# A change to a kernel

A Trainium2 kernel in raw Bass. Each change is traced through the code before it is run; then its result is given, and at the end why.

## The inputs

From the reference program:

~~~python
D_MODEL = 1024
BATCH = 1
SEQ = 1024
DEPTH = 1
CTX_LEN = 256
GRID_W = 64
D_MIX = D_MODEL
W_A = D_MIX // 4
W_B = D_MIX // 4
W_C = D_MIX // 4
W_D = D_MIX - W_A - W_B - W_C
MLSTM_HEADS = 4
MLSTM_HD = W_A // MLSTM_HEADS
MLSTM_CHUNK = 64
SGU_GROUPS = 4
SGU_GD = W_B // SGU_GROUPS
SGU_CHUNK = 128
CONV_WIDTH = 31
CONV_PAD = CONV_WIDTH // 2
S5_P = 16
S5_GROUPS = W_D // S5_P
S5_N = 64
D_FF = -(-8 * D_MODEL // (3 * 256)) * 256
ALPHA = (2 * DEPTH) ** 0.25
BETA = (8 * DEPTH) ** -0.25
LN_EPS = 1e-5
OFF_B = 4 * W_A + 4 * MLSTM_HEADS
OFF_C = OFF_B + 2 * W_B
OFF_D = OFF_C + 2 * W_C
P_IN = OFF_D + W_D
_first_inputs = first_inputs
_narrow_inputs = first_inputs
EPS = 1e-6
CONV_WIDTH_2 = 4
MIX_WIDTH = 2 * D_MODEL
ATT_HEAD_DIM = 64
ATT_WIDTH = MIX_WIDTH // 4
ATT_HEADS = ATT_WIDTH // ATT_HEAD_DIM
Q_BLOCK = 128
SSD_HEAD_DIM = 64
SSD_WIDTH = MIX_WIDTH // 2
SSD_HEADS = SSD_WIDTH // SSD_HEAD_DIM
SSD_GROUPS = 2
SSD_STATE = 128
SSD_CHUNK = 128
DT_MIN = 0.001
def setup_inputs(seed=0):
    out = dict(first_inputs(seed))
    for name, value in second_inputs(seed + 1).items():
        if name != "x":
            out[name + "_2"] = value
    return out
def setup_inputs(seed=0):
    import zlib
    import numpy as np
    out = dict(_drawn_inputs(seed))
    spreads = {}
    factors = {'s5_glu_b': 8.0,
     'norm_g_2': 6.458,
     'q_norm_g_2': 8.0,
     'k_norm_g_2': 8.0,
     'forget_b_2': 8.0,
     'ssd_conv_b_2': 64.0,
     'ssd_dt_bias_2': 2.919,
     'ssd_d_2': 200.0,
     'ssd_norm_g_2': 47.361,
     'lru_conv_b_2': 8.0,
     'lru_w_a_2': 6.585,
     'lru_b_a_2': 200.0,
     'lru_w_x_2': 3.319,
     'lru_b_x_2': 64.0}
    for name, (base, spread) in spreads.items():
        noise = np.random.default_rng([zlib.crc32(name.encode()), seed]).standard_normal(out[name].shape)
        drawn = base * np.exp(spread * noise) if base else spread * noise
        out[name] = jnp.asarray(drawn.astype(out[name].dtype))
    for name, factor in factors.items():
        out[name] = (out[name] * factor).astype(out[name].dtype)
    return out
~~~

## The kernel

This version passes the check below. Parts that the changes do not touch are left out, as marked.

~~~python
import math
from contextlib import ExitStack, contextmanager
import concourse.bass as bass
from concourse import mybir
P = 128
F32 = mybir.dt.float32
ALU = mybir.AluOpType
ACT = mybir.ActivationFunctionType
AX = mybir.AxisListType.X
PSB = 512
D = 1024
KT = D // P
T = 1024
NT = T // P
HALF = 512
TC = 256
# ... lines 17 to 58 left out
class Arena:
    def __init__(self, tensor, size):
        self.t, self.size, self.work = tensor, size, None
    def view(self, at, *shape, parts=P):
        n = math.prod(shape)
        assert at + n <= self.size, (at, shape)
        if at < X0:
            assert at + n <= X0
            v = self.t[0:parts, at:at + n]
        else:
            v = self.work[0:parts, at - X0:at - X0 + n]
        if len(shape) == 2:
            v = v.rearrange("p (a b) -> p a b", b=shape[1])
        elif len(shape) == 3:
            v = v.rearrange("p (a b c) -> p a b c", b=shape[1], c=shape[2])
        return v
# ... lines 75 to 97 left out
BASE = 2048
assert M_SMALL + 384 <= BASE
TILE8 = KT * T
H0 = BASE
X0 = H0 + TILE8
C0 = X0 + TILE8
Z0 = C0 + KT * TC
Z_TILES = 12
KC0 = Z0 + Z_TILES * T
# ... lines 107 to 161 left out
def rounded(nc, S, name, at, *shape):
    return nc.alloc_sbuf_tensor_at(name, [P, *shape], FR, offset=S.base + 4 * at)
def psum(nc, ctx, name, *shape):
    return ctx.enter_context(nc.psum_tensor(name, [P, *shape], F32))
def col(S, name, i=0, n=1, parts=slice(0, P)):
    at, _ = COL[name]
    return S.cols[parts, at + i:at + i + n]
MOD_N = 6 * D // HALF
MOD_H = 2 * D // HALF
def stage_constants(nc, I, S):
    with memory(S) as ctx:
        s = semaphores(nc, S, ctx, "c", "memset masks rows x0 x1 cin turned x_out h_out cols silu dve")
        m = semaphores(nc, S, ctx, "ca", "w0 w1 w2 w3 w4 w5 w6 w7 done rowc rowd turned zero pick")
        A = S.arena
        xtok = A.view(Z0, NT, D)
        ctok = A.view(Z0 + NT * D, NTC, D)
        rows = A.view(Z0 + 10 * D, 3, P)
        HK = KT // 2
        ring = [A.view(Z0 + 11 * D + i * HK * HALF, HK, HALF) for i in range(2 * MOD_H)]
        M_ROWS = 66
        mod_rows = [A.view(Z0 + 28 * D + i * HALF, HALF) for i in range(2)]
        pick = A.view(Z0 + 29 * D, 2)
# ... lines 184 to 363 left out
def log1p_tail(step, nc, e, ln, w, out_t):
# ... lines 365 to 370 left out
    step(nc.vector.tensor_tensor(w, w, ln, ALU.subtract))
# ... lines 372 to 374 left out
def stage_mlstm(nc, I, S):
    A = S.arena
# ... lines 377 to 389 left out
    z = Z0 + 6 * T
    CS = A.view(z, NT * 2, 2 * V1).rearrange("p (i a) (d v) -> p i a d v", a=2, d=2)
    z += NT * 4 * V1
    assert z <= Z0 + 10 * T
# ... lines 394 to 396 left out
    order = [NT, NT + 1] + list(range(NT))
# ... lines 398 to 403 left out
    with memory(S) as ctx:
# ... lines 405 to 409 left out
        with block_of(nc, S) as block:
# ... lines 411 to 498 left out
            def _(pool):
                for n, i in enumerate(order):
# ... lines 501 to 650 left out
def complex_times(step, nc, out, a, b, tmp):
# ... lines 652 to 654 left out
    step(nc.vector.tensor_tensor(o_re, o_re, tmp, ALU.subtract))
# ... lines 656 to 658 left out
def s5_views(S):
    A = S.arena
# ... lines 661 to 673 left out
    V.wv = [A.view(Z0 + i * 2048, DT, S5L * S5P) for i in range(2)]
    V.T = [A.view(SV0, S5G, P), A.view(X0 + V.N_CA, S5G, P)]
# ... lines 676 to 682 left out
    V.ca_back = Z0 + 6 * T
# ... lines 684 to 689 left out
def stage_front(nc, I, S):
    V = s5_views(S)
    A = S.arena
    DT, NS = 2 * KT, S5CC + S5C
    w = I["w_in"].rearrange("l (k p) n -> p (l k) n", p=P)
    tiles = [8, 9, 10, 11, 6, 7, 4, 5, 2, 3, 0, 1]
# ... lines 696 to 737 left out
    acc = A.view(Z0 + 8 * T, 2, T)
# ... lines 739 to 745 left out
    z = Z0 + 11 * T
# ... lines 747 to 749 left out
    wide = A.view(Z0 + 10 * T, DT, 64)
    N = NT + NTC
    z = WR0 + 4 * T
    bias = A.view(Z0 + 11 * T + 256, 16)
# ... lines 754 to 763 left out
    max0 = A.view(Z0 + 10 * T, T)[0:8, :]
    with memory(S) as ctx:
# ... lines 766 to 780 left out
        with block_of(nc, S) as block:
            @block.sync
            def _(sp):
# ... lines 784 to 787 left out
                sp.dma_start(ring[1], w[:, :, first[tiles[1]]:first[tiles[1]] + P]).then_inc(loaded[1], 16)
# ... lines 789 to 1015 left out
            def _(act):
                act.dma_start(ring[0], w[:, :, first[tiles[0]]:first[tiles[0]] + P]).then_inc(loaded[0], 16)
# ... lines 1018 to 1020 left out
                for n in range(2, 4):
                    act.dma_start(ring[n], w[:, :, first[tiles[n]]:first[tiles[n]] + P]).then_inc(loaded[n], 16)
# ... lines 1023 to 1031 left out
                for n, m in enumerate(tiles):
# ... lines 1033 to 1035 left out
                    if n + 4 < Z_TILES:
                        f = first[tiles[n + 4]]
# ... lines 1038 to 1095 left out
            def _(dve):
                step = Chain(dve, p.dve)
                def rate_powers():
# ... lines 1099 to 1104 left out
                    for k, quarter in ((k1, 0.0), (k2, 0.25)):
                        step(nc.vector.tensor_scalar(w1, y, 1.0 / TWO_PI, quarter, ALU.mult, ALU.add))
# ... lines 1107 to 1111 left out
                        if quarter:
# ... lines 1113 to 1263 left out
                def gating_norm():
# ... lines 1265 to 1276 left out
                    for i in range(NT):
                        o = nc.vector.tensor_scalar(S.sv[:, i, :], S.sv[:, i, :], mv[:, i, 0:1], var[:, i:i + 1],
                                                    ALU.subtract, ALU.mult)
# ... lines 1280 to 1286 left out
                def gate_logs():
# ... lines 1288 to 1298 left out
                    nc.vector.tensor_tensor(lf, fg, gx, ALU.subtract).then_inc(q.lf, 1)
                    dve.wait_ge(q.sums, 1)
                    for d in range(2):
                        heads = slice(4 * d, 4 * d + 4)
                        nc.vector.tensor_tensor(S.a[:, 0:NT, heads], kinds[:, 0:NT, d, 0, :], b_sum[:, 0:NT, heads],
                                                ALU.subtract).then_inc(q.a, 1)
# ... lines 1305 to 1330 left out
                def gate_weights():
# ... lines 1332 to 1341 left out
                    for d in range(2):
                        heads = slice(4 * d, 4 * d + 4)
                        here, after = mb[:, d:d + NT, heads], mb[:, 1 - d:1 - d + NT, heads]
                        nc.vector.tensor_tensor(lu[:, 0:NT, heads], S.a[:, 0:NT, heads], after, ALU.subtract)
                        nc.vector.tensor_tensor(lu[:, NT:, heads], S.a[:, NT:, heads],
                                                mb[:, NT * d:NT * d + 1, heads].broadcast_to([P, NTC, 4]), ALU.subtract)
                        nc.vector.tensor_tensor(l_in[:, :, heads], l_in[:, :, heads], here, ALU.add)
                        o = nc.vector.tensor_tensor(ldec[:, :, heads], here, after, ALU.subtract)
# ... lines 1350 to 1385 left out
def stage_s5(nc, I, S):
    V = s5_views(S)
    A = S.arena
# ... lines 1389 to 1395 left out
    g = [A.view(Z0 + 10 * T + 512 + i * 2 * NS, 2, NS) for i in range(2)]
    w = [A.view(Z0 + 10 * T + 512 + (2 + i) * 2 * NS, 2, NS) for i in range(2)]
# ... lines 1398 to 1402 left out
    rows = [A.view(H0 + 6 * T + i * HALF, HALF) for i in range(2)]
    pick = A.view(H0 + 7 * T, 2)
    gw = A.view(H0 + 7 * T + 16, 2, W_MIX)
# ... lines 1406 to 1411 left out
    with memory(S) as ctx:
        s = semaphores(nc, S, ctx, "s6", "back back2 gw dve v read out gelu turned2 ys table glu sig zeros m_hi m_lo")
# ... lines 1414 to 1418 left out
        with block_of(nc, S) as block:
            @block.sync
            def _(sp):
# ... lines 1422 to 1429 left out
                sp.dma_start(wv1, S.spill[:, V.N_CA:V.N_CA + 4 * T].rearrange("p (r n) -> p r n", r=2)[:, :, T:2 * T])\
                    .then_inc(s.back, 16)
# ... lines 1432 to 1443 left out
            def _(pe):
# ... lines 1445 to 1462 left out
                def inputs(n):
                    if n >= 4:
                        pe.wait_ge(s.read, n - 3)
                    if n == KT:
                        pe.wait_ge(s.back, 16)
# ... lines 1468 to 1556 left out
            def _(dve):
                done = 0
                for n in range(0, DT, 2):
# ... lines 1560 to 1570 left out
                    for i in range(2):
                        dve.wait_ge(s.read, n + i + 1)
                        nc.vector.tensor_tensor(g[i][:, 0, :], g[i][:, 0, :], w[i][:, 1, :], ALU.subtract)
# ... lines 1574 to 1586 left out
                    for i in range(2):
                        dve.wait_ge(s.dve, done + 4 + i + 1)
                        nc.vector.tensor_tensor(st[:, 0, n + i, :], st[:, 0, n + i, :], w[i][:, 1, :], ALU.add)
                        c = nc.vector.tensor_tensor(st[:, 1, n + i, :], st[:, 1, n + i, :], w[i][:, 0, :], ALU.subtract)
# ... lines 1591 to 1598 left out
                for d in range(2):
                    dve.wait_ge(s.m_hi, d + 1)
                    nc.vector.tensor_tensor(M_parts[0:8, 4 * d + 2:4 * d + 4, :], S.M[d].rearrange("p (a b) -> p a b", b=HALF),
                                            f32(M_parts[0:8, 4 * d:4 * d + 2, :]), ALU.subtract).then_inc(s.m_lo, 1)
# ... lines 1603 to 1640 left out
def product_order():
    order = [(1, 0)]
    for p in range(1, EARLY):
        order += [(1, p), (2, p - 1)]
    order.append((2, EARLY - 1))
    for p in range(FT + 1):
        if p < FT:
            order.append((6, p))
        if p:
            order.append((4, p - 1))
        if p < FT:
            order.append((5, p))
        if p:
            order.append((3, p - 1))
        if EARLY <= p + 1 < FT:
            order.append((1, p + 1))
        if p < FT:
            order.append((7, p))
        if EARLY <= p + 1 < FT:
            order.append((2, p + 1))
    assert len(order) == PRODUCTS
    return order
def stage_back(nc, I, S):
# ... lines 1664 to 1666 left out
    y1_part = rounded(nc, S, "y1_part", X0 + 2 * TILE8, 2, KT, HALF)
# ... lines 1668 to 1670 left out
    t_part = {kind: rounded(nc, S, f"t{kind}_part", X0 + 4096 * i, 2, HK, HALF) for kind, i in at_of.items()}
# ... lines 1672 to 1675 left out
    ring = [[rounded(nc, S, f"a{i}_{n}", at, HK, P) for n, at in enumerate(ats)] for i, ats in enumerate(ring_at)]
# ... lines 1677 to 1684 left out
    w_part = [rounded(nc, S, f"b{i}_part", w0 + 2816 * i, 2, KT * P) for i in range(2)]
# ... lines 1686 to 1695 left out
    hid_part = [rounded(nc, S, f"hid{k}_part", at, 2, HALF) for k, at in enumerate(hid_at)]
# ... lines 1697 to 1737 left out
    with ExitStack() as ctx:
        s = semaphores(nc, S, ctx, "bk", "x0 x1 raw0 raw1 hi lo used y_hi y_lo out h_hi t h_lo x hid_hi hid_lo"
                                         " acc sums centered squared var root sqrt rs scaled final sent0 sent1 scaled2 hh rest"
                                         " gf ga g0 g1 u0 u1 sw h0 h1 t12 t3 t4 thi tlo q sg t1 t2 c22 c21 c12 sg2 hid1 hid2"
                                         " sa0 sa1 sa2 sa3 sb0 sb1 hr0 hr1 hr2 hr3 back back1 done last qa qb ge3 ge4 ge5 ge6 hraw")
# ... lines 1743 to 1760 left out
        with nc.Block() as block:
            @block.sync
            def _(sp):
# ... lines 1764 to 1856 left out
                for j in range(4 * PAIRS):
# ... lines 1858 to 1864 left out
                    if j == PAIRS - 2:
                        for i in range(2):
                            sp.wait_ge(stored2[i], 16 * PAIRS)
                        sp.dma_start(r[:, 0:HK, cut[0]], kept_r[:, 0:HK, cut[0]]).then_inc(s.back, 16)
                    if j == PAIRS:
                        sp.wait_ge(s.hid_lo, FT)
                        sp.wait_ge(s.back, 16)
                        sp.dma_start(r[:, HK:, cut[0]], kept_r[:, HK:, cut[0]]).then_inc(s.back, 16)
# ... lines 1873 to 1876 left out
            def _(pool):
# ... lines 1878 to 1906 left out
                def sum_2(p):
# ... lines 1908 to 1910 left out
                    pool.tensor_tensor(sums_w[:, 1, :, :], sums_w[:, 0, :, :], a11(p), ALU.subtract).then_inc(s.sw, 1)
                def sum_3(p):
                    if p:
                        pool.wait_ge(s.lo, split(7, p - 1))
                    pool.tensor_tensor(sums_w[:, 2, :, :], a11(p), up(p, 0), ALU.subtract).then_inc(s.sw, 1)
                def sum_4(p):
# ... lines 1917 to 1919 left out
                    pool.tensor_tensor(sums_w[:, 3, :, :], a12(p), sums_w[:, 1, :, :], ALU.subtract).then_inc(s.sw, 1)
# ... lines 1921 to 1946 left out
            def _(pe):
# ... lines 1948 to 2066 left out
                pe.wait_ge(s.last, 3)
# ... lines 2068 to 2078 left out
            def _(act):
# ... lines 2080 to 2196 left out
                def x(half, k):
                    if half == 0:
                        act.wait_ge(s.back, 16 * (k // HK + 1))
# ... lines 2200 to 2328 left out
            def _(dve):
                def y_lo(half, k):
                    dve.wait_ge(s.y_hi, KT * half + k + 1)
                    nc.vector.tensor_tensor(y_part[half][:, 1, k, :], S.yT[:, k, cut[half]],
                                            f32(y_part[half][:, 0, k, :]), ALU.subtract).then_inc(s.y_lo, 1)
                def lo(n, j):
                    dve.wait_ge(s.hi, n + 1)
                    nc.vector.tensor_tensor(w_part[j % 2][:, 1, :], w_raw[:, j % 2, 0:KT * P], f32(w_part[j % 2][:, 0, :]),
                                            ALU.subtract).then_inc(s.lo, 1)
                def lo_product(n):
                    kind, p = products[n]
                    dve.wait_ge(s.hi, FROM_A + n + 1)
                    nc.vector.tensor_tensor(ring[n % 4][1][:, :, :], raw_of(kind, p), f32(ring[n % 4][0][:, :, :]),
                                            ALU.subtract).then_inc(s.lo, 1)
                def lo_out(j):
                    dve.wait_ge(s.hi, FROM_B + j + 1)
                    nc.vector.tensor_tensor(halves_of(w_part[j % 2][:, 1, :]), raw_out(j),
                                            f32(halves_of(w_part[j % 2][:, 0, :])), ALU.subtract).then_inc(s.lo, 1)
# ... lines 2347 to 2359 left out
                def add_last(k):
                    dve.wait_ge(s.out, 3 * KT + k + 1)
                    if k > 1:
                        dve.wait_ge(s.last, k - 1)
                    else:
                        dve.wait_ge(s.sa1, 16 * 6)
                    nc.vector.tensor_tensor(acc_last, r[:, 0, cut[1]] if k == 1 else acc_last, r[:, k, cut[1]], ALU.add)\
                        .then_inc(s.last, 1)
# ... lines 2368 to 2408 left out
                def h_lo(k):
                    kind, i = (1 if k < HK else 2), k % HK
                    dve.wait_ge(s.h_hi, k + 1)
                    nc.vector.tensor_tensor(t_part[kind][:, 1, i, :], t_raw[kind][:, i, :], f32(t_part[kind][:, 0, i, :]),
                                            ALU.subtract).then_inc(s.h_lo, 1)
                def t_sums(i):
                    dve.wait_ge(s.h0, i + 1)
                    dve.wait_ge(s.h1, 2 * i + 1)
                    nc.vector.tensor_tensor(t_raw[5][:, i, :], t_raw[7][:, i, :], r[:, i, cut[0]], ALU.subtract)\
# ... lines 2418 to 2420 left out
                    nc.vector.tensor_tensor(t_raw[6][:, i, :], t_raw[3][:, i, :], t_raw[5][:, i, :], ALU.subtract)\
                        .then_inc(s.t12, 1)
                def t_fourth(i):
                    dve.wait_ge(s.h0, HK + i + 1)
                    dve.wait_ge(s.t12, 2 * i + 2)
                    nc.vector.tensor_tensor(t_raw[4][:, i, :], r[:, HK + i, cut[0]], t_raw[6][:, i, :], ALU.subtract)\
                        .then_inc(s.t4, 1)
                def t_third(i):
                    nc.vector.tensor_tensor(t_raw[7][:, i, :], t_raw[3][:, i, :], t_raw[7][:, i, :], ALU.subtract)\
                        .then_inc(s.t3, 1)
                def t_rest(kind, i):
                    dve.wait_ge(s.thi, T_ACT.index(kind) * HK + i + 1)
                    nc.vector.tensor_tensor(t_part[kind][:, 1, i, :], t_raw[kind][:, i, :], f32(t_part[kind][:, 0, i, :]),
                                            ALU.subtract).then_inc(s.tlo, 1)
# ... lines 2435 to 2463 left out
                def hid_lo(half, q):
                    for i in range(2):
                        k = 2 * q + i
                        dve.wait_ge(s.hid_hi, FT * half + k + 1)
                        nc.vector.tensor_tensor(hid_part[k][:, 1, :], staged(half, q)[:, i, :], f32(hid_part[k][:, 0, :]),
                                                ALU.subtract).then_inc(s.hid_lo, 1)
# ... lines 2470 to 2475 left out
                def rest(half, k):
                    dve.wait_ge(s.hh, KT * half + k + 1)
                    nc.vector.scalar_tensor_tensor(out=S.h2(1, k, half * HALF, HALF), in0=r[:, k, cut[half]],
                                                   scalar=col(S, "norm_g_2", k), in1=f32(S.h2(0, k, half * HALF, HALF)),
                                                   op0=ALU.mult, op1=ALU.subtract).then_inc(s.rest, 1)
# ... lines 2481 to 2621 left out
QK0 = Z0
ZA0 = QK0 + 8 * T
# ... lines 2624 to 2627 left out
class Pieces:
    def __init__(self, nc, S, name, at, slots, cap):
        self.cap, self.slots = cap, slots
        self.raw = [S.arena.view(at + i * cap, cap) for i in range(2)]
        self.part = rounded(nc, S, f"{name}_part", at + 2 * cap, slots, 2, cap)
# ... lines 2633 to 2639 left out
    def lo(self, nc, n, used):
        return nc.vector.tensor_tensor(self.part[:, n % self.slots, 1, 0:used], self.raw[n % 2][:, 0:used],
                                       self.part[:, n % self.slots, 0, 0:used].bitcast(F32), ALU.subtract)
def ssd_small(S):
    A = S.arena
# ... lines 2645 to 2649 left out
class SsdProjection:
    QN, N_SC, N, CAP = 256, 12, 20, 1088
    def __init__(self, nc, I, S, ctx, ps, pt, raw, raw_taken, slot_taken, small_free, stored):
        self.nc, self.I, self.S, self.ps, self.pt, self.raw = nc, I, S, ps, pt, raw
        self.raw_taken, self.slot_taken, self.small_free, self.stored = raw_taken, slot_taken, small_free, stored
        A = S.arena
# ... lines 2656 to 2664 left out
        self.parts = [rounded(nc, S, f"sj_part{i}", at, 2, self.CAP) for i, at in enumerate(places)]
        S.ss_ident = rounded(nc, S, "ss_ident", YY0 + 2048, P)
        S.ss_early = rounded(nc, S, "ss_early", YY0 + 2048 + 128, P)
        self.R = A.view(XC0, SSD_H, P)
        self.quarters = [3, 0, 1, 2]
# ... lines 2670 to 2676 left out
    def part(self, n):
        return self.parts[4 if n == 3 else n % 4]
# ... lines 2679 to 2695 left out
    def lo(self, dve, n):
        s = self.s
        dve.wait_ge(s.hi, n + 1)
        self.nc.vector.tensor_tensor(self.part(n)[:, 1, 0:self.used(n)], self.raw[n % 2][:, 0:self.used(n)],
                                     self.part(n)[:, 0, 0:self.used(n)].bitcast(F32), ALU.subtract).then_inc(s.lo, 1)
    def sync(self, sp):
        s, w, V = self.s, self.w, self.V
        for n in range(self.N):
# ... lines 2704 to 2710 left out
            else:
                q, k = self.quarters[(n - self.N_SC) // 2], (n - self.N_SC) % 2
# ... lines 2713 to 2723 left out
        s, S, u = self.s, self.S, self.unit(n, h)
# ... lines 2725 to 2740 left out
        s, S, ps, pt = self.s, self.S, self.ps, self.pt
# ... lines 2742 to 2787 left out
    def scalar(self, act):
# ... lines 2789 to 2803 left out
        for x, q in enumerate(self.quarters):
# ... lines 2805 to 2832 left out
        s, S, V = self.s, self.S, self.V
# ... lines 2834 to 2841 left out
        nc, S, s, V = self.nc, self.S, self.s, self.V
# ... lines 2843 to 2881 left out
def stage_lru(nc, I, S):
    A = S.arena
    w = I["w_in_2"].rearrange("l (k p) n -> p (l k) n", p=P)
    xc, r, g, m2 = (A.view(Z0 + i * 4 * T, 4, T) for i in range(4))
    W = Pieces(nc, S, "lj", Z0 + 16 * T, 4, T)
# ... lines 2887 to 2894 left out
    S.att_part = rounded(nc, S, "aj_first", Z0, 2, 2, N_ATT)
    att_raw = [A.view(W.end + 3 * T + 64 + i * N_ATT, N_ATT) for i in range(2)]
    with memory(S) as ctx:
# ... lines 2898 to 2903 left out
        with block_of(nc, S) as block:
# ... lines 2905 to 3006 left out
            def _(dve):
# ... lines 3008 to 3054 left out
                for m in range(4):
                    if m == 3:
                        for n in range(2):
                            dve.wait_ge(v.hi, n + 1)
                            nc.vector.tensor_tensor(S.att_part[:, n, 1, :], att_raw[n], S.att_part[:, n, 0, :].bitcast(F32),
                                                    ALU.subtract).then_inc(v.lo, 1)
                    dve.wait_ge(s.free, 10 + 2 * m)
                    nc.vector.tensor_tensor(m2[:, m, :], m2[:, m, :], z[m], ALU.mult).then_inc(s.mixed, 1)
def stage_project_att(nc, I, S):
    A = S.arena
# ... lines 3065 to 3068 left out
    qk = A.view(QK0, 8, T)
# ... lines 3070 to 3078 left out
    S.qk_r = [rounded(nc, S, f"at_qk{m}", FX0 + m * T, T) for m in range(8)]
    S.c_r = rounded(nc, S, "at_c", FX0 + 11 * T, T)
    S.late, S.early = A.view(C0 + T + 256, P), A.view(C0 + T + 384, P)
    S.pick_r = rounded(nc, S, "at_pick", C0 + T + 512, ATT_H)
# ... lines 3083 to 3092 left out
    with memory(S) as ctx:
# ... lines 3094 to 3098 left out
        with block_of(nc, S) as block:
# ... lines 3100 to 3204 left out
            def _(dve):
# ... lines 3206 to 3222 left out
                nc.vector.tensor_tensor(ww, ww, f, ALU.subtract).then_inc(s.logs, 1)
# ... lines 3224 to 3251 left out
                for half in range(2):
# ... lines 3253 to 3255 left out
                    nc.vector.tensor_tensor(S.c_r[at + 32:at + 40, :], S.crow, S.c_r[0:8, :].bitcast(F32), ALU.subtract)
# ... lines 3257 to 3262 left out
def stage_attention(nc, I, S):
    A = S.arena
    NP, G = ATT_H // 2, 4
    qk = A.view(QK0, 8, T)
    v = A.view(VB0, NT * NP, VW).rearrange("p (i a) w -> p i a w", i=NT)
    za = A.view(ZA0, 4, T)
    mix = A.view(MA0, 4, T)
    qk_r, c_r, pick_r, late, early = S.qk_r, S.c_r, S.pick_r, S.late, S.early
    PT = A.view(FX0 + 8 * T, 6, HALF)
    sm = A.view(FX0 + 12 * T, 2, HALF)
    assert FX0 + 13 * T <= SIZE
    X = A.view(ML0, 2 * G, P)
    num = A.view(ML0 + T, 2, HALF)
    inv = A.view(ML0 + 2 * T, 2, HALF)
    MR = rounded(nc, S, "at_MR", ML0 + 3 * T, 2, HALF)
    at = C0 + T
    ones_r = rounded(nc, S, "at_ones", at, P)
    hi = rounded(nc, S, "at_hi", at + 528, 2, G, 2)
    hi32 = hi[:, :, :, :].bitcast(F32)
    ct = A.view(at + 560, NT, ATT_H)
    mx = A.view(at + 624, 2 * G * 2, 2).rearrange("p (x i e) n -> p x i e n", x=2, e=2)
    nm = A.view(at + 656, 2 * G, 2).rearrange("p (x i) e -> p x i e", x=2)
    r16 = A.view(at + 688, 2, 64)[0:16]
    part = (slice(0, 64), slice(64, 128))
# ... lines 3287 to 3292 stand in the diff
        p, g = halves[n]
        return [(p, i, c) for i in range(G * g, G * g + G) for c in range(g + 1)]
    def weights_of(n):
        p, g = halves[n]
        return [(p, g, j) for j in range(G * g + G)]
    order = [(0, "max", u) for u in scores_of(0)] + [(0, "turn", None)] + [(1, "max", u) for u in scores_of(1)]
    for n in range(H):
        ahead = scores_of(n + 2) if n + 2 < H else []
        for b, u in enumerate(weights_of(n)):
            order.append((n, "soft", u))
            if b == 1 and n + 1 < H:
                order.append((n + 1, "turn", None))
            if ahead:
                order.append((n + 2, "max", ahead[b]))
    max_units = [(n, *u) for n, kind, u in order if kind == "max"]
    soft_units = [u for n in range(H) for u in weights_of(n)]
    nth_max = {u: k for k, u in enumerate(max_units)}
    nth_end = {u: k for k, u in enumerate(u for u in max_units if (u[3] + 1) * HALF > u[2] * P)}
    nth_soft = {u: k for k, u in enumerate(soft_units)}
    last_soft = [nth_soft[weights_of(n)[-1]] for n in range(H)]
    def key_width(i, c):
        return min(HALF, (i + 1) * P - c * HALF)
    def ends(i, c):
        return (c + 1) * HALF > i * P
    def query_columns(g, j):
# ... lines 3318 to 3324 stand in the diff
        po = psum(nc, ctx, "at_o", 2, PSB)
        banks, freed = {}, []
        for n, kind, u in order:
            if kind == "max":
                k = nth_max[(n, *u)]
                for e in range(2):
                    banks[(n, u, e)] = len(freed)
                    freed.append((s.logits, 2 * k + e + 1))
            elif kind == "turn":
                banks[(n, "turn")] = len(freed)
                freed.append((s.mr, n + 1))
        with block_of(nc, S) as block:
            @block.sync
            def _(sp):
                sp.dma_start(A.view(H0, TILE8), S.kept_mix[0]).then_inc(s.back, 16)
                for n in range(H - 1):
                    sp.wait_ge(s.sums, 2 * n + 2)
                    for e in range(2):
                        sp.dma_start(S.sums[0][n, e:e + 1, :], sm[64 - 64 * e:65 - 64 * e, n % 2, :]).then_inc(s.to, 16)
                    sp.wait_ge(s.to, 32 * n + 32)
                    if n >= 2:
                        sp.wait_ge(s.away, 16 * n - 16)
                    sp.dma_start(r16[:, n % 2, :], S.sums[0][n].rearrange("e (q s) -> (e q) s", s=64))\
                        .then_inc(fro[n % 2], 16)
                    if n == H - 3:
                        sp.wait_ge(s.scores, 2 * len(max_units))
                        sp.dma_start(W.raw_of(0, MT, P), w_out[:, :, 0:P]).then_inc(s.fw0, 16)
                        sp.wait_ge(s.fw0, 16)
                        sp.dma_start(W.raw_of(1, MT, P), w_out[:, :, P:2 * P]).then_inc(s.fw1, 16)
                sp.wait_ge(s.back, 16)
                sp.wait_ge(s.fw1, 16)
            @block.tensor
            def _(pe):
# ... lines 3358 to 3377 left out
                for n, kind, u in order:
# ... lines 3379 to 3398 left out
                    else:
# ... lines 3400 to 3410 left out
                        for e in range(2):
                            mm = pe.matmul(pw[:, y[e], a:HALF], qk[part[e], 4 + p, j * P:(j + 1) * P],
                                           qk[part[e], p, g * HALF + a:(g + 1) * HALF], start=False, stop=True)
                            mm.then_inc(s.soft, 1)
# ... lines 3415 to 3418 left out
            def _(act):
# ... lines 3420 to 3424 left out
                def numerators(n):
                    act.wait_ge(s.pv, last_soft[n] + 1)
# ... lines 3427 to 3430 left out
                for n, kind, u in order:
                    if kind == "turn":
                        act.wait_ge(s.turned, n + 1)
                        if n >= 2:
                            act.wait_ge(s.soft, 2 * last_soft[n - 2] + 2)
                        nc.scalar.activation(MR[:, n % 2, :], pr[:, banks[(n, "turn")] % 3, :], ACT.Copy).then_inc(s.mr, 1)
                    elif kind == "soft":
# ... lines 3438 to 3442 left out
                        for e in range(2):
                            act.wait_ge(s.soft, 2 * k + e + 1)
# ... lines 3445 to 3454 left out
                        if n == H - 1 and j in (2, 3):
                            act.wait_ge(s.fw0, 16)
                            nc.scalar.activation(W.part[:, 0, 0, (j - 2) * T:(j - 1) * T],
                                                 W.raw[0][:, (j - 2) * T:(j - 1) * T], ACT.Copy).then_inc(s.fhi, 1)
                numerators(H - 1)
                for e in range(2):
                    nc.scalar.activation(inv[part[e], (H - 1) % 2, :], po[part[1 - e], e, :], ACT.Copy).then_inc(s.num, 1)
            @block.gpsimd
            def _(pool):
                pool.memset(ones_r[:, :].bitcast(F32), 1.0).then_inc(s.set, 1)
                for n, (p, g) in enumerate(halves[:H - 1]):
                    cut = slice(g * HALF, (g + 1) * HALF)
                    pool.wait_ge(s.num, 2 * n + 2)
                    pool.tensor_tensor(num[:, n % 2, :], num[:, n % 2, :], za[:, p, cut], ALU.mult).then_inc(s.zaed, 1)
                    pool.wait_ge(s.rec, n + 1)
                    pool.dma_start(S.sums[1][n].rearrange("e (q s) -> (e q) s", s=64), r16[:, n % 2, :])\
                        .then_inc(s.away, 16)
                    pool.wait_ge(s.away, 16 * n + 16)
                    if n >= 2:
                        pool.wait_ge(s.out, n - 1)
                    for e in range(2):
                        pool.dma_start(inv[part[e], n % 2, :], S.sums[1][n, e:e + 1, :].broadcast_to([64, HALF]))\
                            .then_inc(s.bcast, 16)
                    pool.wait_ge(s.bcast, 32 * n + 32)
                    pool.wait_ge(s.zaed, n + 1)
                    pool.tensor_tensor(mix[:, p, cut], num[:, n % 2, :], inv[:, n % 2, :], ALU.mult).then_inc(s.out, 1)
            @block.vector
            def _(dve):
# ... lines 3483 to 3485 left out
                def sums(n):
                    dve.wait_ge(s.pv, last_soft[n] + 1)
# ... lines 3488 to 3492 left out
                def reciprocals(n):
                    dve.wait_ge(fro[n % 2], 16 * (n // 2 + 1))
                    nc.vector.reciprocal(r16[:, n % 2, :], r16[:, n % 2, :]).then_inc(s.rec, 1)
                for n, kind, u in order:
                    if kind == "max":
# ... lines 3498 to 3508 left out
                        if u == scores_of(n)[-1]:
                            dve.wait_ge(s.logits, 2 * k + 2)
                            step(nc.vector.tensor_reduce(nm[:, n % 2, :, :], mx[:, n % 2, :, :, :], AX, ALU.max,
                                                         negate=True))
                            step(nc.vector.tensor_copy(hi[:, n % 2, :, :], nm[:, n % 2, :, :]))
                            if n >= 2:
                                dve.wait_ge(s.turned, n - 1)
                            xs = X[:, G * (n % 2):G * (n % 2) + G, :].rearrange("p i (e r) -> p i e r", e=2)
                            nc.vector.tensor_copy(xs[:, :, :, 0], hi32[:, n % 2, :, :])
                            nc.vector.tensor_tensor(xs[:, :, :, 1], nm[:, n % 2, :, :], hi32[:, n % 2, :, :],
                                                    ALU.subtract).then_inc(s.x, 1)
                    elif kind == "soft":
                        p, g, j = u
                        if j >= G * g:
                            k = nth_soft[u]
                            a = query_columns(g, j)
                            for e in range(2):
                                dve.wait_ge(s.soft, 2 * k + e + 1)
                                b = pw[:, (2 * k + e) % 3, a:a + P]
                                nc.vector.tensor_tensor(b, b, early, ALU.add).then_inc(s.early, 1)
                        if j == 0 and n:
# ... lines 3530 to 3535 stand in the diff
                                nc.vector.tensor_tensor(W.part[:, 0, 1, a * T:(a + 1) * T], W.raw[0][:, a * T:(a + 1) * T],
                                                        W.part[:, 0, 0, a * T:(a + 1) * T].bitcast(F32), ALU.subtract)\
                                    .then_inc(s.flo, 1)
                reciprocals(H - 2)
                n, (p, g) = H - 1, halves[H - 1]
                dve.wait_ge(s.num, 2 * H)
                nc.vector.tensor_tensor(num[:, n % 2, :], num[:, n % 2, :], za[:, p, g * HALF:(g + 1) * HALF], ALU.mult)\
                    .then_inc(s.last, 1)
                dve.wait_ge(s.num, 2 * H + 2)
                nc.vector.reciprocal(inv[:, n % 2, :], inv[:, n % 2, :]).then_inc(s.inv, 1)
                dve.wait_ge(s.inv, 1)
                dve.wait_ge(s.last, 1)
                nc.vector.tensor_tensor(mix[:, p, g * HALF:(g + 1) * HALF], num[:, n % 2, :], inv[:, n % 2, :], ALU.mult)
def stage_ssd(nc, I, S):
    A = S.arena
    NC, HG = T // SSD_C, SSD_H // SSD_G
    zs = A.view(ZS0, NT, SSD_W)
    xt = A.view(XT0, NT, SSD_W)
    bt = A.view(BT0, NT, SSD_G * SSD_N)
# ... lines 3555 to 3573 left out
    with memory(S) as ctx:
        s = semaphores(nc, S, ctx, "ss", "consts sent R skip xdt xds G seg E M offs decayed added Y summed y_ok kept st_mm"
                                      " upd sq ms root inv diag turned outa outd")
# ... lines 3577 to 3580 left out
        with block_of(nc, S) as block:
# ... lines 3582 to 3703 left out
            def _(dve):
# ... lines 3705 to 3712 left out
                def norm(c):
                    dve.wait_ge(s.root, c + 1)
                    nc.vector.reciprocal(ms[:, c, :], ms[:, c, :]).then_inc(s.inv, 1)
                    dve.wait_ge(s.inv, c + 1)
# ... lines 3717 to 3751 left out
                        norm(c - 1)
                        dve.wait_ge(s.added, c)
                    dve.wait_ge(s.Y, c + 1)
                    nc.vector.tensor_tensor(flat(pd[:, :, :]), flat(pd[:, :, :]), y, ALU.add).then_inc(s.summed, 1)
                    dve.wait_ge(s.summed, c + 1)
                    nc.vector.tensor_tensor(zs[:, c, :], flat(pd[:, :, :]), zs[:, c, :], ALU.mult).then_inc(s.y_ok, 1)
                    if c == 0:
                        products(1)
                    if c + 1 < NC:
                        dve.wait_ge(s.st_mm, c + 1)
                        if c:
                            dve.wait_ge(s.kept, c)
                            k = nc.vector.tensor_tensor(st, st, flat(po[:, :, :]), ALU.add)
                        else:
                            k = nc.vector.tensor_copy(st, flat(po[:, :, :]))
                        k.then_inc(s.upd, 1)
                mean(NC - 1)
                norm(NC - 1)
                out(NC - 2)
                out(NC - 1)
# ... lines 3772 to 3779 stand in the diff
    ot = [A.view(Z0 + 16 * T + i * T, NT, P) for i in range(2)]
# ... lines 3781 to 3797 stand in the diff
        pt = psum(nc, ctx, "fo_t", 4, PSB)
        raw, xs, sent = (s.r0, s.r1), (s.x0, s.x1), (s.o0, s.o1)
        with block_of(nc, S) as block:
            @block.sync
            def _(sp):
                def load(n):
                    if n > 2:
                        sp.wait_ge(s.lo, n - 2)
                    sp.dma_start(W.raw_of(n, MT, P), w[:, :, n * P:(n + 1) * P]).then_inc(raw[n % 2], 16)
                sp.dma_start(A.view(ML0, 4 * T), S.kept_mix[1]).then_inc(s.lru, 16)
                for n in range(KT):
                    if n >= 2:
                        load(n)
                        sp.wait_ge(s.sum, 2 * n - 2)
                    sp.dma_start(x2[n % 2], kept[:, n, :]).then_inc(xs[n % 2], 16)
                    if n >= 2:
                        sp.wait_ge(s.copied, 2 * n - 2)
                        sp.dma_start(out[:, :, (n - 2) * P:(n - 1) * P], ot[n % 2]).then_inc(sent[n % 2], 16)
                for n in range(KT, KT + 2):
                    sp.wait_ge(s.copied, 2 * n - 2)
                    sp.dma_start(out[:, :, (n - 2) * P:(n - 1) * P], ot[n % 2]).then_inc(sent[n % 2], 16)
                for n in range(2):
                    sp.wait_ge(sent[n], 16 * KT // 2)
            @block.tensor
            def _(pe):
                def turn(n):
                    pe.wait_ge(s.sum, 2 * n + 2)
                    if n >= 2:
                        pe.wait_ge(s.copied, 2 * n - 2)
                    for i in range(NT):
                        t = pe.transpose(pt[:, 2 * (n % 2) + i // 4, (i % 4) * P:(i % 4 + 1) * P], r[:, i * P:(i + 1) * P],
                                         S.ident)
                    t.then_inc(s.turned, 1)
                for n in range(KT):
                    if n:
                        pe.wait_ge(s.lo, n)
                    part = [W.part_of(n, a, MT, P) for a in range(2)]
                    for h in range(2):
                        u = 2 * n + h
# ... lines 3837 to 3843 stand in the diff
                                               start=(k == order[0] and j == 0), stop=(k == order[-1] and j == 2))
                        mm.then_inc(s.done, 1)
                        if n and h == 0:
                            turn(n - 1)
                turn(KT - 1)
            @block.scalar
            def _(act):
                def hi(n):
                    if n >= 2:
                        act.wait_ge(raw[n % 2], 16 * (n // 2))
                        act.wait_ge(s.done, 2 * n - 2)
                    W.hi(nc, n, 2 * T).then_inc(s.hi, 1)
                def copy(n):
                    act.wait_ge(s.turned, n + 1)
                    if n >= 2:
                        act.wait_ge(sent[n % 2], 16 * (n // 2))
                    for h in range(2):
                        nc.scalar.activation(ot[n % 2][:, 4 * h:4 * h + 4, :],
                                             pt[:, 2 * (n % 2) + h, :].rearrange("p (i f) -> p i f", f=P), ACT.Copy)\
                            .then_inc(s.copied, 1)
                for kind, v, i in parts:
                    if v == 3 and i == 0:
                        act.wait_ge(s.lru, 16)
                    nc.scalar.activation(part_at(HI[v], kind, i), part_at(A.view(H0 + 4 * v * T, 4, T), kind, i), ACT.Copy)\
                        .then_inc(s.mhi, 1)
# ... lines 3869 to 3875 left out
            def _(dve):
# ... lines 3877 to 3879 left out
                for n, (kind, v, i) in enumerate(parts):
                    dve.wait_ge(s.mhi, n + 1)
                    nc.vector.tensor_tensor(part_at(LO[v], kind, i), part_at(A.view(H0 + 4 * v * T, 4, T), kind, i),
                                            part_at(HI[v], kind, i).bitcast(F32), ALU.subtract).then_inc(s.mlo, 1)
# ... lines 3884 to 3895 left out
def mixer_views(S):
    A = S.arena
    S.xT = A.view(X0, KT, T)
    S.ctxT = A.view(C0, KT, TC)
    S.z = A.view(Z0, Z_TILES, T)
    S.kct = A.view(KC0, NTC, W_MIX)
    S.vt = A.view(VT0, (NT + NTC) * HEADS, HD + 1)
    S.gates = A.view(GT0, NT + NTC, 16)
    S.sv = A.view(SV0, NT, W_MIX)
    S.htok = A.view(Z0 + 10 * T, NT * HEADS, HD).rearrange("p (i h) d -> p i h d", h=HEADS)
    S.crow = A.view(C0, T)[0:ATT_H, :]
def build(nc, I, out, upto=99, dumps=()):
    used_semaphores[0] = 0
    with ExitStack() as ctx:
        S = Views()
        S.group = None
        S.base = -(-nc.sbuf_base // 32) * 32
        arena = ctx.enter_context(nc.sbuf_tensor("arena", [P, X0], F32))
        A = S.arena = Arena(arena, SIZE)
        S.ident, S.ones, S.mean, S.t_le, S.t_ge, S.t_lt, S.t_gt, S.blk = (
            A.view(m, P) for m in (M_IDENT, M_ONES, M_MEAN, M_TLE, M_TGE, M_TLT, M_TGT, M_BLK))
        S.cols = A.view(M_COLS, N_COLS)
        S.mod = A.view(M_MOD, 48, 2)
        S.cs = A.view(M_CS, KT, 2)
        S.sc1 = A.view(M_SC1, KT, 2)
        S.sc2 = A.view(M_SC2, KT)
        S.x_w, S.x_b, S.h_w, S.h_b = (A.view(M_WX + 8 * i, KT) for i in range(4))
        S.hT = A.view(H0, KT, T)
        S.yT = S.hT
        S.a = A.view(M_SMALL, NT + NTC, 8)
        S.expn = A.view(M_SMALL + 80, NT, 8)
        S.u = A.view(M_SMALL + 144, NT + NTC, 8)
        S.w_in = A.view(M_SMALL + 224, NT, 8).rearrange("p i (e a d) -> p i e a d", e=2, a=2)
        S.floor = A.view(M_SMALL + 288, NT, 8).rearrange("p i (e a d) -> p i e a d", e=2, a=2)
        S.decay = A.view(M_SMALL + 352, NT, 4)
        S.M = [A.view(H0 + d * T, T)[0:8, :] for d in range(2)]
        S.out = out
        S.kept = [nc.dram_tensor(f"kept_{i}", (P, TILE8), F32, kind="Internal").ap() for i in range(2)]
        S.kept_r = nc.dram_tensor("kept_r", (P, KT, T), F32, kind="Internal").ap()
        S.kept_hid = nc.dram_tensor("kept_hid", (P, 2, FT, HALF), F32, kind="Internal").ap()
        S.spill = nc.dram_tensor("spilled", (P, 10752), F32, kind="Internal").ap()
        S.kept_u = nc.dram_tensor("kept_u", (P, 2, S5L, S5C + 2 * S5CC), F32, kind="Internal").ap()
        S.sums = [nc.dram_tensor(f"sums_{i}", (2 * ATT_H, 2, HALF), F32, kind="Internal").ap() for i in range(2)]
        S.kept_mix = [nc.dram_tensor(f"kept_mix_{i}", (P, k * T), F32, kind="Internal").ap() for i, k in enumerate((8, 4))]
        S.first_half = rounded(nc, S, "h_part", X0, 2, KT, HALF)
        S.second_half = rounded(nc, S, "h2_part", H0, KT, T)
        S.h2 = lambda part, k, at, n: S.first_half[:, part, k, at:at + n] if at < HALF else \
# ... lines 3943 to 3975 left out
~~~

## The check

Each version is built for the chip and then run in the instruction-level simulator with its race detector on. The run must end, and the outputs must be finite and agree with the reference within bounds. A version can fail by a data race, a semaphore race, a deadlock, NaN or inf, wrong values, a read of memory that it has not written, or a refusal by the build. The simulator fills memory that was never written with NaN and refuses most reads of bytes that still belong to an earlier tile. The race detector takes semaphore waits and drains, with what follows from them, as order. Queue order serves between TensorE's matmuls and transposes, except in the row-tile case below; on another engine it does not order a compute instruction's write after an earlier compute instruction's read, whatever the distance. It also counts as data races, when nothing orders them, two engines on one PSUM bank and 32-partition quadrant, reads included; two matmuls from different row tiles of one tiling mode into one bank and quadrant; and two Pool instructions in which different Q7 cores both read or both write the same 16 partitions, the cores being counted from each operand's start partition. A wait on an engine's compute instruction covers its earlier compute instructions. Most reads of SBUF or PSUM bytes last written under another tensor's name are refused, padding included.

## Change 1, to the kernel above

~~~diff
--- before.py
+++ after.py
@@ -3287,6 +3287,10 @@
     rows = (slice(0, 40), slice(64, 104))
     W = S.w_fo = Pieces(nc, S, "fo", FX0, 2, 2 * T)
     w_out = I["w_out_2"].rearrange("l (k p) n -> p (l k) n", p=P)
+    S.fo_early = rounded(nc, S, "fo_early", QK0, 8, T)
+    mix_hi = S.fo_early[:, 0:8:2, :]
+    mix_raw = A.view(H0, 4, T)
+    mix_lo = S.fo_early_lo = rounded(nc, S, "fo_early_lo", H0, 4, T)
     halves = [(p, g) for p in range(NP) for g in range(2)]
     H = len(halves)
     def scores_of(n):
@@ -3318,7 +3322,7 @@
         return max(0, (j - G * g) * P)
     with memory(S) as ctx:
         s = semaphores(nc, S, ctx, "at", "set ct ctc q_a scores late early logits m hi x turned mr soft exped pv num sums to"
-                                         " fro0 fro1 rec away bcast zaed inv out back fw0 fw1 fhi flo last")
+                                         " fro0 fro1 rec away bcast zaed inv out back fw0 fw1 fhi flo last mhi mlo")
         fro = (s.fro0, s.fro1)
         pr = psum(nc, ctx, "at_s", 3, PSB)
         pw = psum(nc, ctx, "at_w", 3, PSB)
@@ -3530,6 +3534,15 @@
                             sums(n - 1)
                         if j == 0 and n >= 2:
                             reciprocals(n - 2)
+                        if n == H - 1 and j < 4:
+                            quarter = slice(2 * P * j, 2 * P * (j + 1))
+                            if j == 0:
+                                dve.wait_ge(s.back, 16)
+                                dve.wait_ge(s.soft, 2 * last_soft[H - 3] + 2)
+                            nc.vector.tensor_copy(mix_hi[:, :, quarter], mix_raw[:, :, quarter]).then_inc(s.mhi, 1)
+                            dve.wait_ge(s.mhi, j + 1)
+                            nc.vector.tensor_tensor(mix_lo[:, :, quarter], mix_raw[:, :, quarter],
+                                                    mix_hi[:, :, quarter].bitcast(F32), ALU.subtract).then_inc(s.mlo, 1)
                         if n == H - 1 and j == 4:
                             for a in range(2):
                                 dve.wait_ge(s.fhi, a + 1)
@@ -3772,8 +3785,9 @@
 def stage_out(nc, I, S):
     A = S.arena
     w = I["w_out_2"].rearrange("l (k p) n -> p (l k) n", p=P)
-    HI = [rounded(nc, S, f"fo_hi{i}", Z0 + 4 * i * T, 4, T) for i in range(4)]
-    LO = [rounded(nc, S, f"fo_lo{i}", H0 + 4 * i * T, 4, T) for i in range(4)]
+    HI = [S.fo_early[:, i:8:2, :] for i in range(2)] + \
+        [rounded(nc, S, f"fo_hi{i}", Z0 + 4 * i * T, 4, T) for i in range(2, 4)]
+    LO = [S.fo_early_lo] + [rounded(nc, S, f"fo_lo{i}", H0 + 4 * i * T, 4, T) for i in range(1, 4)]
     W = S.w_fo
     x2 = [A.view(C0 + i * T, T) for i in range(2)]
     r = A.view(W.end, T)
@@ -3781,17 +3795,17 @@
     assert W.end + T <= SIZE and FX0 >= Z0 + 18 * T
     kept = S.kept[1].rearrange("p (k t) -> p k t", t=T)
     out = S.out.rearrange("b (i p) f -> p (b i) f", p=P)
-    parts = [("quarters", 0, i) for i in range(4)] + [("tiles", q // 4, q % 4) for q in range(8, 16)] + \
-        [("quarters", 1, i) for i in range(4)]
+    parts = [("tiles", q // 4, q % 4) for q in range(8, 16)] + [("quarters", 1, i) for i in range(4)]
     def ready(k, h):
-        return (k - 4) // 2 + 1 + 12 * h if 4 <= k < 12 else 5 + k if k < 4 else k - 3
+        return (k - 4) // 2 + 1 + 8 if 4 <= k < 12 else 1 + k if k < 4 else k - 7
     def part_at(v, kind, i):
         return v[:, :, i * 2 * P:(i + 1) * 2 * P] if kind == "quarters" else v[:, i, :]
     def moving(v, k, h):
         if k < 4 or k >= 12:
             return v[2 if k < 4 else 3][:, k % 4, h * HALF:(h + 1) * HALF]
         return v[h][:, :, (k - 4) * P:(k - 3) * P]
-    order = list(range(4, 12)) + list(range(4)) + list(range(12, 16))
+    EARLY_TILES = range(4, 12)
+    order = list(EARLY_TILES) + list(range(4)) + list(range(12, 16))
     with memory(S) as ctx:
         s = semaphores(nc, S, ctx, "fo", "r0 r1 hi lo lru mhi mlo done x0 x1 sum turned copied o0 o1")
         ps = psum(nc, ctx, "fo_ps", 4, PSB)
@@ -3837,7 +3851,7 @@
                         if u >= 4:
                             pe.wait_ge(s.sum, u - 3)
                         for k in order:
-                            if n == 0:
+                            if n == 0 and (h or k not in EARLY_TILES):
                                 pe.wait_ge(s.mlo, ready(k, h))
                             for j, (a, b) in enumerate(THREE):
                                 mm = pe.matmul(ps[:, u % 4, :], part[a][:, k, :], moving((HI, LO)[b], k, h),
~~~

### Trace

1. The diff, hunk by hunk.
 - Hunk 1: new rounded tensors `fo_early` (at `QK0`, [8, T]) and `fo_early_lo` (at `H0`, [4, T]), plus views `mix_hi` (slots 0, 2, 4, 6) and `mix_raw`.
 - Hunk 2: attention semaphores `mhi` and `mlo`.
 - Hunk 3: in the Vector loop, four copy and subtract pairs at n = H-1, j = 0..3.
 - Hunk 4: `HI[0]`, `HI[1]` become even and odd slots of `fo_early`; `LO[0]` becomes `fo_early_lo`.
 - Hunk 5: `parts` loses the four v = 0 quarters, `ready` is renumbered, and `EARLY_TILES` is named.
 - Hunk 6: TensorE skips `s.mlo` for n = 0, h = 0, k in 4..11.

2. Space and shapes. `QK0 = Z0`, so `fo_early` covers Z0 to Z0+8T, exactly where the old `fo_hi0` and `fo_hi1` lay; `fo_hi2` still begins at Z0+8T, which is `ZA0`. `fo_early_lo` takes H0 to H0+4T, the old `fo_lo0`. Nothing grows. `mix_hi[:, :, quarter]` is [128, 4, 256], and j = 0, 1, 2, 3 give columns 0:256, 256:512, 512:768 and 768:1024. All T columns are covered once.

3. Which `qk` bytes does the early high part overwrite? Attention reads `qk[part[e], 4 + p, ...]` and `qk[part[e], p, ...]`. With NP = 4, `halves` is (0,0), (0,1), (1,0), (1,1), (2,0), (2,1), (3,0), (3,1), H = 8. Slots 0 and 4 serve p = 0, slots 2 and 6 serve p = 2. Odd slots 1, 5, 3, 7 serve p = 1 and p = 3. The halves still live at n = 7 are p = 3, slots 3 and 7, which `mix_hi` never touches. The strided choice avoids the live slots.

4. Is TensorE finished with p = 2 before the write? The wait is `s.soft, 2 * last_soft[H - 3] + 2`, H - 3 = 5, half (2,1). Soft units have 4 weights for g = 0 and 8 for g = 1: n = 0..5 hold 4+8+4+8+4+8 = 36, so `last_soft[5]` = 35 and the wait is for 72. Each unit makes two increments, one on each `mm` that reads `qk`. The count 72 therefore means that the last p = 2 matmul completed, and a wait on an engine's compute instruction covers its earlier compute instructions. Only TensorE is printed as incrementing it.

5. Could a later max unit still read slot 0, 2, 4 or 6? The max matmul lines are left out. `ahead` is empty for n = 6 and 7, so the last max unit belongs to half 7 and is ordered within n = 5. Vector has also waited `s.logits` for its maxima before reaching n = 7. Either way, those reads are behind it.

6. Raw data at H0. `sp.dma_start(A.view(H0, TILE8), S.kept_mix[0]).then_inc(s.back, 16)` is SP's first instruction, waiting on nothing. Vector waits `s.back` 16 at j = 0, the full increment, which the Trainium skill's DMA page says is the only value meaning that all data has landed. The bytes are written under the arena's name, and `mix_raw` is a view of the arena since H0+4T <= X0.

7. In-place subtract. Pair j copies `mix_raw` into `mix_hi` and increments `s.mhi`; `dve.wait_ge(s.mhi, j + 1)` follows, then the subtract reads raw and high and writes `mix_lo` over the same raw bytes. Is the write ordered after the copy's read? Yes: the wait is on the copy's completion, values 1, 2, 3, 4. It also closes the same-engine read of `mix_hi`, for which the Trainium skill's VectorE page names a semaphore as one cure. The subtract's own input and output coincide element for element, and that page gives `tensor_tensor` no two-port mode, so no half-split hazard arises. Quarter j+1 uses other columns, so raw bytes there still carry the arena's name.

8. Operands. Both inputs start at partition 0, in SBUF; the output is float32r, like the Vector `tensor_copy` into `hi` in this stage. The step-2 slice only changes the slot stride to 2T, within dim 1; partitions come from dim 0.

9. Deadlock in attention? Vector at n = 7, j = 0 waits for soft count 72. TensorE issues those in n = 5, and for them needs Vector's early adds of n = 5 and the maxima, all earlier in Vector's program. The new instructions wait on nothing that Vector has yet to do. ACT's `fhi` depends on `fw0` and soft units, so the j = 4 block stays reachable.

10. Semaphore race on the new names: `mhi` and `mlo` are each incremented by Vector alone, in order; `mlo` in attention has no waiter. stage_out's `mhi` and `mlo` belong to its own "fo" set. The allocator's body is left out; two extra names on 34, beside the larger "bk" set, give no visible reason for refusal.

11. New `parts` in stage_out: indices 0..3 are v = 2 tiles, 4..7 v = 3 tiles, 8..11 v = 1 quarters. `ready` checks: k = 0 gives 1, k = 3 gives 4; k = 12 gives 5, k = 15 gives 8; k = 4, 5 give 9, k = 10, 11 give 12. Each is the index of its part plus one. For h = 0 the waits run 1..4 then 5..8; for h = 1 they begin at 9..12. The v = 3, i = 0 entry still carries the `s.lru` wait, and no earlier entry reads ML0.

12. Does h = 0, k = 4..11 read finished data without the wait? `moving` picks `HI[0]` and `LO[0]`, the names written in attention under those same tensors. The crossing is the stage boundary, whose code is left out; `W.part` slot 0 takes the identical path, its low half written by Vector at j = 4, after the new pairs, and read at n = 0 with no in-stage wait. The ordering that covers that later Vector instruction covers these.

13. ACT writing `HI[1]` during h = 0 fills odd slots, while TensorE reads even ones: disjoint bytes. The v = 1 low writes go to H0+4T..8T, apart from `LO[0]`. No remaining entry touches v = 0, so nobody reads H0 as arena after `mix_lo`. Lines 3869 to 3875 and 3884 to 3895 are left out; the printed loops need 12 entries consistently.

14. Weighing: the riskiest access is `tensor_copy` into `mix_hi` over live `qk` storage; it is closed by `dve.wait_ge(s.soft, 2 * last_soft[H - 3] + 2)` together with the even-slot stride. The unguarded h = 0 reads rest on the stage boundary that `W.part` also uses. No printed line leads to a failure, so the forecast is that the version passes.

Verdict before the run: it passes the check (chance of passing: 87 in 100).

### Result

The version passed the check. It also gave the right result on a Trainium2 chip.

## Why change 1 passed

A near version read memory that it had not written, or went out of bounds:

~~~text
RuntimeError: Attempt to read data for sbuf tensor fo_lo0_18092 (id: 110) accessed memory that's potentially conflicting with
  - fo_early_lo_16149 (line 163, 
~~~

From that version to this one:

~~~diff
--- before.py
+++ after.py
@@ -3291,5 +3291,5 @@
     mix_hi = S.fo_early[:, 0:8:2, :]
     mix_raw = A.view(H0, 4, T)
-    mix_lo = rounded(nc, S, "fo_early_lo", H0, 4, T)
+    mix_lo = S.fo_early_lo = rounded(nc, S, "fo_early_lo", H0, 4, T)
     halves = [(p, g) for p in range(NP) for g in range(2)]
     H = len(halves)
@@ -3788,5 +3788,5 @@
     HI = [S.fo_early[:, i:8:2, :] for i in range(2)] + \
         [rounded(nc, S, f"fo_hi{i}", Z0 + 4 * i * T, 4, T) for i in range(2, 4)]
-    LO = [rounded(nc, S, f"fo_lo{i}", H0 + 4 * i * T, 4, T) for i in range(4)]
+    LO = [S.fo_early_lo] + [rounded(nc, S, f"fo_lo{i}", H0 + 4 * i * T, 4, T) for i in range(1, 4)]
     W = S.w_fo
     x2 = [A.view(C0 + i * T, T) for i in range(2)]
~~~

The place most easily broken is the tensor name under which the low part at `H0` is read. Attention writes those bytes through `mix_lo`, and stage_out's TensorE reads them through `LO[0]`. The check's rule decides: most reads of bytes last written under another tensor's name are refused, and this matmul read is one of them.

`mix_lo = S.fo_early_lo = rounded(nc, S, "fo_early_lo", H0, 4, T)` stores the handle, and `LO = [S.fo_early_lo] + ...` reuses it, so writer and reader share one name. The near version kept `mix_lo` local and let `LO` allocate `fo_lo0` at the same address. Its message names exactly that pair: a read of `fo_lo0_18092` conflicting with `fo_early_lo_16149`. The addresses are equal, so this is a naming refusal in the simulator. Whether a chip would mind is not run.

The other risk is `mix_hi` landing on `qk`. `mix_hi = S.fo_early[:, 0:8:2, :]` takes slots 0, 2, 4, 6, while the last pair p = 3 uses slots 3 and 7. `dve.wait_ge(s.soft, 2 * last_soft[H - 3] + 2)`, that is 72, waits for the p = 2 weight matmuls. The in-place subtract is held behind its copy by `dve.wait_ge(s.mhi, j + 1)`.

The trace in hindsight. Step 12 decided it: `LO[0]` is "written in attention under those same tensors", which is what the near version lacked. One count is false: step 10 adds the two names to 34, but the attention list before the change holds 33, so it becomes 35; the forecast does not rest on that number. Steps 5 and 12 rested on left-out lines: the max matmuls, and the ordering at the stage boundary, inferred from `W.part`. Steps 10 and 13 also leaned on unseen code, the semaphore allocator and the remaining stage_out loops. The pass settles these for the checker, and the correct chip run agrees. The other recounts hold: 36 soft units before n = 6, a wait of 72, and 12 parts with `ready` running 1 to 12. Step 14 ranked the write over `qk` as riskiest; the near version's run failed on the name instead.

To carry over. When a change moves the writing of a buffer into an earlier stage of such a kernel, check that the later stage reads through the same tensor handle, not a second allocation at the same address, besides checking that earlier readers of those bytes are finished.
